# A change to a kernel

A Trainium2 kernel in Tile. Each change is traced through the code before it is run; then its result is given, and at the end why.

## The inputs

From the reference program:

~~~python
D_MODEL = 1024
BATCH = 1
SEQ = 1024
DEPTH = 1
HEAD_DIM = 64
ROPE_THETA = 10000.0
NORM_EPS = 1e-6
NEG_INF = -1e30
FORCE_SCORE = 1e9
DIFF_HEADS = 4
DIFF_VDIM = 2 * HEAD_DIM
DIFF_Q_BLOCK = 128
NSA_HEADS = 8
NSA_KV_GROUPS = 2
NSA_HPG = NSA_HEADS // NSA_KV_GROUPS
CMP_LEN = 32
CMP_STRIDE = 16
CMP_HIDDEN = 4 * HEAD_DIM
SEL_LEN = 64
SEL_TOPK = 16
WINDOW = 512
NSA_Q_BLOCK = 64
D_FF = int(math.ceil(8 * D_MODEL / 3 / 256)) * 256
DIFF_QK = DIFF_HEADS * 2 * HEAD_DIM
DIFF_V = DIFF_HEADS * DIFF_VDIM
NSA_Q = NSA_HEADS * HEAD_DIM
NSA_KV = NSA_KV_GROUPS * HEAD_DIM
NSA_GATES = 3 * NSA_HEADS
MERGE_GATES = 2 * D_MODEL
IN_SPLITS = (DIFF_QK, DIFF_QK, DIFF_V, NSA_Q, NSA_KV, NSA_KV, NSA_KV, NSA_KV, NSA_KV, NSA_KV, NSA_GATES, MERGE_GATES)
IN_DIM = sum(IN_SPLITS)
A_WIDTH = DIFF_V
B_WIDTH = NSA_HEADS * HEAD_DIM
kernel_name = "hybrid_diffattn_nsa_block"
_drawn_inputs = setup_inputs
def setup_inputs(seed: int = 0) -> dict:
    key = jax.random.key(seed)
    ks = jax.random.split(key, 22)
    def nrm(k, shape, scale):
        return jax.random.normal(k, shape, jnp.float32) * scale
    return {
        "x": nrm(ks[0], (BATCH, SEQ, D_MODEL), 1.0),
        "positions": jnp.tile(jnp.arange(SEQ, dtype=jnp.int32)[None, :], (BATCH, 1)),
        "attn_norm_g": 1.0 + nrm(ks[1], (DEPTH, D_MODEL), 0.02),
        "w_in": nrm(ks[2], (DEPTH, D_MODEL, IN_DIM), D_MODEL ** -0.5),
        "diff_lambda": nrm(ks[3], (DEPTH, 4, HEAD_DIM), 0.1),
        "diff_subln_g": 1.0 + nrm(ks[4], (DEPTH, DIFF_VDIM), 0.02),
        "cmp_pe_k": nrm(ks[5], (DEPTH, CMP_LEN, HEAD_DIM), 0.1),
        "cmp_pe_v": nrm(ks[6], (DEPTH, CMP_LEN, HEAD_DIM), 0.1),
        "cmp_k_w1": nrm(ks[7], (DEPTH, CMP_LEN * HEAD_DIM, CMP_HIDDEN), (CMP_LEN * HEAD_DIM) ** -0.5),
        "cmp_k_w2": nrm(ks[8], (DEPTH, CMP_HIDDEN, HEAD_DIM), CMP_HIDDEN ** -0.5),
        "cmp_v_w1": nrm(ks[9], (DEPTH, CMP_LEN * HEAD_DIM, CMP_HIDDEN), (CMP_LEN * HEAD_DIM) ** -0.5),
        "cmp_v_w2": nrm(ks[10], (DEPTH, CMP_HIDDEN, HEAD_DIM), CMP_HIDDEN ** -0.5),
        "w_branch_a": nrm(ks[11], (DEPTH, A_WIDTH, D_MODEL), A_WIDTH ** -0.5),
        "w_branch_b": nrm(ks[12], (DEPTH, B_WIDTH, D_MODEL), B_WIDTH ** -0.5),
        "w_out": nrm(ks[13], (DEPTH, D_MODEL, D_MODEL), D_MODEL ** -0.5),
        "ffn_norm_g": 1.0 + nrm(ks[14], (DEPTH, D_MODEL), 0.02),
        "w_gate": nrm(ks[15], (DEPTH, D_MODEL, D_FF), D_MODEL ** -0.5),
        "w_up": nrm(ks[16], (DEPTH, D_MODEL, D_FF), D_MODEL ** -0.5),
        "w_down": nrm(ks[17], (DEPTH, D_FF, D_MODEL), D_FF ** -0.5),
        "final_norm_g": 1.0 + nrm(ks[18], (D_MODEL,), 0.02),
    }
def setup_inputs(seed=0):
    import zlib
    import numpy as np
    out = dict(_drawn_inputs(seed))
    spreads = {}
    factors = {'attn_norm_g': 3.133,
     'diff_lambda': 8.0,
     'diff_subln_g': 6.299,
     'cmp_pe_k': 8.0,
     'cmp_pe_v': 3.65,
     'cmp_k_w1': 2.866,
     'cmp_k_w2': 2.907,
     'ffn_norm_g': 4.174,
     'final_norm_g': 2.9}
    for name, (base, spread) in spreads.items():
        noise = np.random.default_rng([zlib.crc32(name.encode()), seed]).standard_normal(out[name].shape)
        drawn = base * np.exp(spread * noise) if base else spread * noise
        out[name] = jnp.asarray(drawn.astype(out[name].dtype))
    for name, factor in factors.items():
        out[name] = (out[name] * factor).astype(out[name].dtype)
    return out
~~~

## The kernel

This version passes the check below. Parts that the changes do not touch are left out, as marked.

~~~python
import math
from contextlib import ExitStack
import concourse.bass as bass
import concourse.tile as tile
from concourse import mybir
from concourse._compat import with_exitstack
F32 = mybir.dt.float32
R = mybir.dt.float32r
I32 = mybir.dt.int32
BF = mybir.dt.bfloat16
AF = mybir.ActivationFunctionType
OP = mybir.AluOpType
AX = mybir.AxisListType.X
PSUM = bass.MemoryType.PSUM
S = 1024
OPTB = lambda br, j: False
SCA = lambda br, j: False
JORD = (3, 0, 2, 1)
MGF = lambda n, N: N * ((n + 1) / N) ** 1.0
TK = dict(schedule_with_timeline_sim=True)
D = 1024
NT = S // 128
KD = D // 128
HD = 64
DH = 4
NH = 8
NC = 63
DFF = 2816
NF = DFF // 128
EPS = 1e-6
BIG = 1e30
LAM_INIT = 0.8 - 0.6 * math.exp(-0.3 * 0)
QSCALE = -(HD ** -0.5)
COL_DQ, COL_DK, COL_DV, COL_NQ = 0, 512, 1024, 1536
COL_KC, COL_KS, COL_GATE, COL_MG = 2048, 2304, 2816, 2840
INV_FREQ = [1.0, 0.7498942017555237, 0.5623413324356079, 0.4216965138912201, 0.3162277638912201,
# ... lines 37 to 43 left out
def pieces(value, bits, n):
    out, rest = [], value
    for _ in range(n):
        e = math.floor(math.log2(rest)) - bits + 1
        p = math.floor(rest / 2.0 ** e) * 2.0 ** e
        out.append(p)
        rest -= p
    return out
def bcast_rows(ap, n, extra=()):
    return bass.AP(tensor=ap.tensor, offset=ap.offset, ap=[[0, 128], [1, n]])
@with_exitstack
def hybrid_block(ctx: ExitStack, tc: tile.TileContext, x, positions, attn_norm_g, w_in, diff_lambda,
                 diff_subln_g, cmp_pe_k, cmp_pe_v, cmp_k_w1, cmp_k_w2, cmp_v_w1, cmp_v_w2, w_branch_a,
                 w_branch_b, w_out, ffn_norm_g, w_gate, w_up, w_down, final_norm_g, out):
    nc = tc.nc
    V, A, G, T = nc.vector, nc.scalar, nc.gpsimd, nc.tensor
    x, out = x[0], out[0]
    w_in, w_branch_a, w_branch_b, w_out = w_in[0], w_branch_a[0], w_branch_b[0], w_out[0]
    w_gate, w_up, w_down = w_gate[0], w_up[0], w_down[0]
    mg_dram = [tc.dram_tile((128, S), F32, name="mgd%d" % i) for i in range(2 * KD)]
    ya_dram = [tc.dram_tile((128, S), F32, name="yad%d" % i) for i in range(DH)]
    def pool(name, bufs=1, **kw):
        return tc.tile_pool(name=name, bufs=bufs, reuse_waits="tile", **kw)
    const = ctx.enter_context(pool("const"))
    ident = const.tile([128, 128], F32, name="ident")
    G.memset(ident, 0.0)
    G.affine_select(ident, ident, pattern=[[-1, 128]], compare_op=OP.not_equal, fill=1.0, base=0,
                    channel_multiplier=1)
    causal = const.tile([128, 128], F32, name="causal")
    winmask = const.tile([128, 128], F32, name="winmask")
    G.memset(causal, 0.0)
    G.affine_select(causal, causal, pattern=[[-1, 128]], compare_op=OP.is_ge, fill=BIG, base=0,
                    channel_multiplier=1)
    G.memset(winmask, 0.0)
    G.affine_select(winmask, winmask, pattern=[[1, 128]], compare_op=OP.is_gt, fill=BIG, base=0,
                    channel_multiplier=-1)
    epst = const.tile([128, 1], F32, name="epst")
    V.memset(epst, EPS)
    identb = const.tile([128, 128], BF, name="identb")
    causalb = const.tile([128, 128], BF, name="causalb")
    winb = const.tile([128, 128], BF, name="winb")
    G.tensor_copy(identb, ident)
    G.tensor_copy(causalb, causal)
    G.tensor_copy(winb, winmask)
    def mm3(ps, pairs):
        n = len(pairs)
        for i, ((ah, al), (bh, bl)) in enumerate(pairs):
            T.matmul(ps, ah, bh, start=(i == 0), stop=False)
            T.matmul(ps, ah, bl, start=False, stop=False)
            last = T.matmul(ps, al, bh, start=False, stop=(i == n - 1))
        return last
    def rsqrt(pool, shape, ss, scale, name):
        a = pool.tile(shape, F32, name=name + "_a", bufs=2)
        r = pool.tile(shape, F32, name=name + "_r", bufs=2)
        t = pool.tile(shape, F32, name=name + "_t", bufs=2)
        A.activation(t, ss, AF.Sqrt, scale=scale, bias=epst)
        V.tensor_scalar(a, ss, scale, EPS, op0=OP.mult, op1=OP.add)
# ... lines 101 to 109 left out
    def norm_transpose(pool, psum, ptag, srcs, gain, dst_h, dst_l, tcol, eng=G, ubufs=2, ss=None):
        n = len(srcs)
        known = ss is not None
        if not known:
            ss = pool.tile([128, 2], F32, name="ss", bufs=2)[:, :n]
        sq = pool.tile([128, D], F32, name="sq", bufs=1) if eng is G else None
        us = [pool.tile([128, D], F32, name="u", bufs=ubufs) for _ in srcs]
        for i, src in enumerate(srcs):
            if eng is G:
                G.tensor_mul(us[i], src, gain)
            if not known:
                A.activation(sq if eng is G else us[i], src, AF.Square, accum_out=ss[:, i:i + 1])
        r = rsqrt(pool, [128, n], ss, 1.0 / D, "nrm%d" % n)
        for i, (src, u) in enumerate(zip(srcs, us)):
# ... lines 124 to 126 left out
            else:
                V.scalar_tensor_tensor(u, src, ri, gain, op0=OP.mult, op1=OP.mult)
            tp = psum.tile([128, KD, 128], F32, name=ptag, bufs=2)
            for k in range(KD):
                T.transpose(tp[:, k, :], u[:, k * 128:(k + 1) * 128], ident)
            hs = dst_h[:, :, tcol:tcol + 128]
            A.activation(hs, tp, AF.Copy)
            V.tensor_sub(dst_l[:, :, tcol:tcol + 128], tp, hs)
            tcol += 128
    att = ctx.enter_context(ExitStack())
# ... lines 137 to 140 left out
    uh = ac.tile([128, KD, S], R, name="uh")
    ul = ac.tile([128, KD, S], R, name="ul")
    ropeC = ac.tile([128, NT, 2, HD], F32, name="ropeC")
    ropeS = ac.tile([128, NT, 2, HD], F32, name="ropeS")
    nlam = ac.tile([128, 1], F32, name="nlam")
    gsub = ac.tile([128, 128], F32, name="gsub")
# ... lines 147 to 149 left out
    def tr_tile():
        return psum.tile([128, 4, 128], F32, name="tr", bufs=pcfg["tr"])
    def mm_tile(n):
        t = psum.tile([128, 512], F32, name="mm", bufs=pcfg["mm"])
        return t[:, :n]
    def s_tile():
        return psum.tile([128, 1024], F32, name="s", bufs=2)
    def chunks(w):
        return [(c, min(512, w - c)) for c in range(0, w, 512)]
    def load_weights(wp, parts, cap, rawbufs=1):
        width = sum(n for _, n in parts)
        whs, wls = [], []
        for k0 in range(0, KD, 2):
            if k0 % 4 == 0:
                raw = wp.tile([128, 4, cap], F32, name="pw_raw", bufs=rawbufs)[:, :, :width]
                c = 0
                for c0, n in parts:
                    nc.sync.dma_start(raw[:, :, c:c + n], w_in[k0 * 128:(k0 + 4) * 128, c0:c0 + n].rearrange(
                        "(k p) n -> p k n", p=128))
                    c += n
            rk = raw[:, k0 % 4:k0 % 4 + 2]
            wh = wp.tile([128, 2, cap], R, name="pw_h%d" % k0)[:, :, :width]
            wl = wp.tile([128, 2, cap], R, name="pw_l%d" % k0)[:, :, :width]
            V.tensor_copy(wh, rk)
            V.tensor_sub(wl, rk, wh)
            whs += [wh[:, 0], wh[:, 1]]
            wls += [wl[:, 0], wl[:, 1]]
        return whs, wls
    def project(w, tb, n):
        ps = mm_tile(n)
        ts = slice(tb * 128, (tb + 1) * 128)
        pst_last[0] = mm3(ps, [((uh[:, k, ts], ul[:, k, ts]), (w[0][k], w[1][k])) for k in range(KD)])
        return ps
    def rope_parts(ps, shape, C, Sn):
        n = math.prod(shape)
        v1 = work.tile([128, 256], F32, name="t1")[:, :n]
        v2 = work.tile([128, 256], F32, name="t2")[:, :n]
        if len(shape) == 3:
            v1, v2, pv = [v.rearrange("p (a b c) -> p a b c", a=shape[0], b=shape[1]) for v in (v1, v2, ps)]
        else:
            v1, v2, pv = [v.rearrange("p (a c) -> p a c", a=shape[0]) for v in (v1, v2, ps)]
        V.tensor_mul(v1, pv, C)
        V.tensor_mul(v2[..., 0:32], pv[..., 32:64], Sn[..., 0:32])
        V.tensor_mul(v2[..., 32:64], pv[..., 0:32], Sn[..., 32:64])
        return v1, v2
    def split_pair(dst, src, eng=V):
        hi = dst[..., 0, :]
        eng.tensor_copy(hi.bitcast(R), src)
        eng.tensor_sub(dst[..., 1, :], src, hi)
    def flat(ap):
        return ap.rearrange("p a b -> p (a b)")
    dwx = ExitStack()
    dw = dwx.enter_context(pool("dw"))
    def head_weights(h):
        return load_weights(dw, [(COL_DQ + h * 128, 128), (COL_DK + h * 128, 128), (COL_DV + h * 128, 128)], 384,
                            rawbufs=2)
    with pool("setup", side="right") as sp:
        posi = sp.tile([128, NT], I32, name="posi")
        nc.scalar.dma_start(posi, positions[0].rearrange("(t p) -> p t", p=128))
        xts = [sp.tile([128, D], F32, name="xt", bufs=4)]
        nc.sync.dma_start(xts[0], x[0:128, :])
        gB = sp.tile([128, D], F32, name="gB")
        nc.scalar.dma_start(gB, bcast_rows(attn_norm_g[0], D))
        warm = sp.tile([128, 1], F32, name="warm")
        V.memset(warm, 1.0)
        A.activation(warm, warm, AF.Sqrt)
        inv = sp.tile([128, 32], F32, name="inv")
        for i, f in enumerate(INV_FREQ):
            G.memset(inv[:, i:i + 1], f)
        pos = sp.tile([128, NT], F32, name="pos")
        V.tensor_copy(pos, posi)
        sh = [128, NT, 32]
        ang = sp.tile(sh, F32, name="ang")
        kk = sp.tile(sh, F32, name="kk")
        kb = sp.tile(sh, F32, name="kb")
        magic = 1.5 * 2.0 ** 23
        def cycles(dst, src):
            V.tensor_scalar(dst, src, 1.0 / (2.0 * math.pi), magic, op0=OP.mult, op1=OP.add)
            V.tensor_scalar(dst, dst, magic, None, op0=OP.subtract)
        def rope_angles():
# ... lines 230 to 251 left out
        for tbs in ((0,), (1,), (2, 3), (4, 5), (6, 7)):
            for tb in tbs:
                if tb > 0:
                    xts.append(sp.tile([128, D], F32, name="xt", bufs=4))
                    nc.sync.dma_start(xts[tb], x[tb * 128:(tb + 1) * 128, :])
            if tbs[0] == 1:
                w0 = head_weights(0)
# ... lines 259 to 262 left out
    with pool("da", bufs=2) as da, pool("mgp") as mgp:
        st = {}
        def d_project(n):
            h, i = divmod(n, NT)
            if i == 0:
                st["w"] = w0 if h == 0 else head_weights(h)
                st["kT", h] = da.tile([128, 2, S], R, name="kT")
                st["vv", h] = da.tile([128, NT, 2, 128], R, name="vv")
# ... lines 271 to 274 left out
            t1, t2 = rope_parts(ps[:, :256], (2, 2, HD), ropeC[:, i, :, None, :].to_broadcast(shp),
                                ropeS[:, i, :, None, :].to_broadcast(shp))
            A.activation(vv[:, i, 0], ps[:, 256:384], AF.Copy)
            V.tensor_sub(vv[:, i, 1], ps[:, 256:384], vv[:, i, 0])
            qd = da.tile([128, 2, 2, HD], F32, name="qd")
            for d_ in range(2):
                G.tensor_add(qd[:, :, d_], t1[:, 0], t2[:, 0])
            kf = da.tile([128, 2, HD], F32, name="kf")
            G.tensor_add(kf, t1[:, 1], t2[:, 1])
            ks = da.tile([128, 2, 2, HD], F32, name="ks")
            split_pair(ks, kf, G)
            st["qk", n] = (qd, ks)
        def d_transpose(n):
            h, i = divmod(n, NT)
            qd, ks = st.pop(("qk", n))
            tp = tr_tile()
            for c in range(2):
                T.transpose(tp[:, c], flat(qd[:, c]), ident)
                T.transpose(tp[:, 2 + c], flat(ks[:, c]), ident)
            qh = da.tile([128, 2, 128], R, name="qh")
            ql = da.tile([128, 2, 128], R, name="ql")
            A.activation(qh, tp[:, 0:2], AF.Copy)
            V.tensor_sub(ql, tp[:, 0:2], qh)
            A.activation(st["kT", h][:, :, i * 128:(i + 1) * 128], tp[:, 2:4], AF.Copy)
            st["q", n] = (qh, ql)
        def d_scores(n):
            h, i = divmod(n, NT)
            W = (i + 1) * 128
            qh, ql = st.pop(("q", n))
            kT = st["kT", h]
            mn = da.tile([128, 2], F32, name="mn")
            sm = da.tile([128, 2], F32, name="sm")
            rc = da.tile([128, 2], F32, name="rc")
            p0 = da.tile([128, S], F32, name="p0")[:, :W]
# ... lines 309 to 325 left out
        def d_values(n):
            h, i = divmod(n, NT)
            p0 = st.pop(("p", n))
            if i == 0:
                st["y", h] = (da.tile([128, NT, 128], F32, name="yraw"), da.tile([128, NT], F32, name="yss"))
            yraw, yss = st["y", h]
            o = psum.tile([128, 256], F32, name="o", bufs=1)
            parts = []
            for b0 in range(0, i + 1, 4):
# ... lines 335 to 338 left out
                ah = da.tile([128, 4, 128], R, name="ah")
                al = da.tile([128, 4, 128], R, name="al")
# ... lines 341 to 348 left out
            ot = da.tile([128, 128], F32, name="ot")
# ... lines 350 to 352 left out
        def d_norm(h):
            yraw, yss = st.pop(("y", h))
            rs = rsqrt(da, [128, NT], yss, 1.0 / 128, "sub")
            V.tensor_scalar(rs, rs, 1.0 - LAM_INIT, None, op0=OP.mult)
            for i in range(NT):
                V.scalar_tensor_tensor(yraw[:, i], yraw[:, i], rs[:, i:i + 1], gsub, op0=OP.mult, op1=OP.mult)
            nc.gpsimd.dma_start(ya_dram[h], flat(yraw))
        def lam_scalar():
            lam = da.tile([128, 4, HD], F32, name="lam", bufs=1)
            nc.gpsimd.dma_start(flat(lam), bcast_rows(diff_lambda[0], 4 * HD))
            nc.gpsimd.dma_start(gsub, bcast_rows(diff_subln_g[0], 128))
            lp = da.tile([128, 2, HD], F32, name="lp", bufs=1)
            ls = da.tile([128, 2], F32, name="ls", bufs=1)
            V.tensor_mul(lp, lam[:, 0:4:2, :], lam[:, 1:4:2, :])
            V.tensor_reduce(ls, lp, op=OP.add, axis=AX)
            A.activation(ls, ls, AF.Exp)
            V.tensor_sub(nlam, ls[:, 1:2], ls[:, 0:1])
            V.tensor_scalar(nlam, nlam, -LAM_INIT, None, op0=OP.add)
        def merge_unit(u):
            blk, half = divmod(u, 2)
            if half == 0:
                raw = mgp.tile([128, KD, 128], F32, name="mg_raw")
                wh = mgp.tile([128, KD, 128], R, name="mg_h", bufs=2)
                wl = mgp.tile([128, KD, 128], R, name="mg_l", bufs=2)
                c0 = COL_MG + blk * 128
                nc.sync.dma_start(raw, w_in[:, c0:c0 + 128].rearrange("(k p) n -> p k n", p=128))
                V.tensor_copy(wh, raw)
                V.tensor_sub(wl, raw, wh)
                st["mg"] = (wh, wl)
            wh, wl = st["mg"]
            hs = slice(half * 512, half * 512 + 512)
            with tc.issue_after(st["last"].ins):
                ps = psum.tile([128, 512], F32, name="mg", bufs=1)
                mm3(ps, [((wh[:, k], wl[:, k]), (uh[:, k, hs], ul[:, k, hs])) for k in range(KD)])
            mst = mgp.tile([128, 512], F32, name="mg_st", bufs=2)
            A.activation(mst, ps, AF.Copy)
            nc.gpsimd.dma_start(mg_dram[blk][:, hs], mst)
        N = DH * NT
        mg_done = [0]
        def mg_target(n):
            return int(MGF(n, N) + 1e-6)
        for n in range(-2, N):
# ... lines 395 to 404 left out
            if n >= 0:
                while mg_done[0] < mg_target(n):
                    merge_unit(mg_done[0])
                    mg_done[0] += 1
                if n >= NT and n % NT == 0:
                    d_norm(n // NT - 1)
        d_norm(DH - 1)
    dwx.close()
    pst.close()
# ... lines 414 to 417 left out
    gates = nks.tile([128, NT, 24], F32, name="gates")
    kC = nks.tile([128, 2, 2, HD], R, name="kC")
    vC = nks.tile([128, 2, 2, 128], R, name="vC")
    cmask = nks.tile([128, NT, HD], BF, name="cmask")
    nka = att.enter_context(pool("nka", side="right"))
    kNs, vNs = [], []
    def kv_tiles(pl, j):
        vNs.append(pl.tile([128, NT, 2, 2, HD], R, name="vN%d" % j))
        kNs.append(pl.tile([128, 2, 2, S], R, name="kN%d" % j))
# ... lines 427 to 432 left out
    pe = cp.tile([128, 2, 2, HD], F32, name="pe")
    for j, src in enumerate((cmp_pe_k, cmp_pe_v)):
        for var in range(2):
            nc.gpsimd.dma_start(pe[:, j, var, :], bass.AP(
                tensor=src.tensor, offset=src.offset + var * 16 * HD, ap=[[0, 8], [HD, 16], [1, HD]]))
    cm32 = cp.tile([128, NT, HD], F32, name="cm32")
    G.memset(cm32, 0.0)
    G.affine_select(cm32, cm32, pattern=[[128, NT], [-16, HD]], compare_op=OP.is_ge, fill=BIG, base=-31,
                    channel_multiplier=1)
    G.tensor_copy(cmask, cm32)
    xC = cp.tile([128, 2, 2, 2, 2, S // 2], R, name="xC")
    def pipelined(first, second, items, lag=1):
        buf = []
        for it in items:
            buf.append((it, first(it)))
            if len(buf) > lag:
                second(*buf.pop(0))
        for b in buf:
            second(*b)
    kst = {}
    def k_project(it):
# ... lines 454 to 458 left out
        ps = project(kst["w"], tb, 280 if kind == "c" else 256)
        sh = [128, 2, HD]
        if kind == "q":
# ... lines 462 to 464 left out
            qf = work2.tile([128, 4, HD], F32, name="xf")
            G.tensor_add(qf, t1, t2)
            qs = work2.tile([128, 4, 2, HD], F32, name="xs", bufs=4)
# ... lines 468 to 472 left out
        if kind == "kv":
            kd = work2.tile([128, 2, 2, HD], F32, name="xc")
            for d_ in range(2):
                G.tensor_add(kd[:, :, d_], t1, t2)
            vN = vNs[j]
            A.activation(vN[:, tb, :, 0], pv, AF.Copy)
            V.tensor_sub(vN[:, tb, :, 1], pv, vN[:, tb, :, 0])
            return kd
        A.activation(gates[:, tb], ps[:, 256:280], AF.Copy)
        xc = work2.tile([128, 2, 2, HD], F32, name="xc")
        G.tensor_add(xc[:, 0], t1, t2)
        A.activation(xc[:, 1], pv, AF.Copy)
        out_ = []
        for jj in range(2):
            xs = work2.tile([128, 2, 2, 2, HD], F32, name="xs", bufs=4)
# ... lines 488 to 494 left out
    def k_transpose(it, data):
        kind, j, tb = it
        ts = slice(tb * 128, (tb + 1) * 128)
        if kind == "q":
            tp = tr_tile()
            for b in range(4):
                T.transpose(tp[:, b], flat(data[:, b]), ident)
            A.activation(qN[:, j * 4:j * 4 + 4, ts], tp, AF.Copy)
        elif kind == "kv":
            tp = tr_tile()
            for g in range(2):
                T.transpose(tp[:, g], flat(data[:, g]), ident)
            kN = kNs[j]
            A.activation(kN[:, 0, :, ts], tp[:, 0:2], AF.Copy)
            V.tensor_sub(kN[:, 1, :, ts], tp[:, 0:2], kN[:, 0, :, ts])
        else:
            for jj in range(2):
                tp = tr_tile()
                for g in range(2):
                    for var in range(2):
                        T.transpose(tp[:, g * 2 + var], flat(data[jj][:, g, var]), ident)
                hs_ = slice(tb * 64, tb * 64 + 64)
                for par in range(2):
                    rows = slice(par * 64, par * 64 + 64)
                    hi = xC[rows, 0, jj, :, :, hs_].rearrange("p v g t -> p g v t")
                    src = tp[rows, :, par::2].rearrange("p (g v) t -> p g v t", g=2)
                    A.activation(hi, src, AF.Copy)
                    V.tensor_sub(xC[rows, 1, jj, :, :, hs_].rearrange("p v g t -> p g v t"), src, hi)
    pipelined(k_project, k_transpose, [("c", 0, tb) for tb in range(NT)] + [("kv", 0, tb) for tb in range(NT)])
    for j, (w1, w2) in enumerate(((cmp_k_w1, cmp_k_w2), (cmp_v_w1, cmp_v_w2))):
        hc = mm_tile(256)[:127]
        w1v = w1[0].rearrange("(m p) n -> p m n", p=128)
        w2s = cp.tile([128, 2, 2, HD], F32, name="w2s")
        for r in range(2):
            nc.gpsimd.dma_start(w2s[:, :, r], w2[0].rearrange("(f p) n -> p f n", p=128))
        for mc in range(0, 16, 4):
            raw = cp.tile([128, 4, 256], F32, name="w1_raw", bufs=2)
            wh = cp.tile([128, 4, 256], R, name="w1_h", bufs=2)
            wl = cp.tile([128, 4, 256], R, name="w1_l", bufs=2)
            nc.sync.dma_start(raw, w1v[:, mc:mc + 4, :])
            A.activation(wh, raw, AF.Copy)
            V.tensor_sub(wl, raw, wh)
            for b in range(4):
                m = mc + b
                sv = [flat(xC[:, v, j, m // 8])[:, m % 8 + (m // 8) * 8:m % 8 + (m // 8) * 8 + 8 * 126 + 1:8]
                      for v in range(2)]
                T.matmul(hc, sv[0], wh[:, b], start=(m == 0), stop=False)
                T.matmul(hc, sv[0], wl[:, b], start=False, stop=False)
                T.matmul(hc, sv[1], wh[:, b], start=False, stop=(m == 15))
        hs = cp.tile([128, 256], F32, name="hs")
        A.activation(hs[:127], hc, AF.Silu)
        hT = cp.tile([128, 2, 128], F32, name="hT")
        tp = tr_tile()
        for f in range(2):
            T.transpose(tp[:, f, :127], hs[:127, f * 128:(f + 1) * 128], ident[:127, :127])
        V.memset(hT, 0.0)
        V.tensor_copy(hT[:, :, 0:63], tp[:, 0:2, 0:63])
        V.tensor_copy(hT[:, :, 64:127], tp[:, 0:2, 64:127])
        if j == 0:
            kp = mm_tile(128)
            for f in range(2):
                T.matmul(kp, flat(w2s[:, f]), hT[:, f], start=(f == 0), stop=(f == 1))
            kp = kp.rearrange("p (a b) -> p a b", a=2)
            V.tensor_copy(kC[:, 0], kp)
            V.tensor_sub(kC[:, 1], kp, kC[:, 0])
        else:
            V.memset(vC.bitcast(F32), 0.0)
            hd = cp.tile([128, 2, 2, HD], F32, name="hd")
            for g in range(2):
# ... lines 564 to 566 left out
                for f in range(2):
                    T.matmul(vp, flat(hd[:, f]), w2s[:, f, 0], start=(f == 0), stop=(f == 1))
                for par in range(2):
                    rows = slice(par * 64, par * 64 + 64)
                    V.tensor_copy(vC[rows, g, par, 0:64], vp[rows])
                    V.tensor_sub(vC[rows, g, par, 64:128], vp[rows], vC[rows, g, par, 0:64])
# ... lines 573 to 575 left out
    qN = nkb.tile([128, NH, S], R, name="qN")
# ... lines 577 to 584 left out
    ybT = ybp.enter_context(pool("yb")).tile([128, NH // 2, S], F32, name="ybT")
    yap = ybp.enter_context(pool("ya"))
    ya = [yap.tile([128, DH, S], R, name="ya%d" % i) for i in range(2)]
    def ya_transpose(h):
        yr = yap.tile([128, NT, 128], F32, name="yr")
        nc.sync.dma_start(flat(yr), ya_dram[h])
        for i0 in (0, 4):
            tp = tr_tile()
            for b in range(4):
                T.transpose(tp[:, b], yr[:, i0 + b], ident)
            dst = [y[:, h, i0 * 128:i0 * 128 + 512] for y in ya]
            A.activation(dst[0], flat(tp), AF.Copy)
            V.tensor_sub(dst[1], flat(tp), dst[0])
    with pool("na", bufs=2) as na:
        nst = {}
        sh8 = [128, NH, HD]
        def n_cmp(j):
            for a in range(2):
                i = 2 * j + a
                ts = slice(i * 128, (i + 1) * 128)
                cs = s_tile()[:, :512]
                T.matmul(cs, identb, cmask[:, i:i + 1, :].to_broadcast(sh8), start=True, stop=False)
                for h in range(NH):
                    for v in range(2):
                        T.matmul(cs[:, h * 64:h * 64 + 64], qN[:, h, ts], kC[:, v, h // 4], start=False,
                                 stop=(h == NH - 1 and v == 1))
                cs = cs.rearrange("p (a b) -> p a b", a=NH)
                pc = na.tile(sh8, F32, name="pc", bufs=8)
                cst = na.tile([128, NH], F32, name="cst")
                V.tensor_reduce(cst, cs, op=OP.min, axis=AX)
                V.tensor_sub(pc, cs, cst[:, :, None].to_broadcast(sh8))
                A.activation(pc, pc, AF.Exp, scale=-1.0)
                V.tensor_reduce(cst, pc, op=OP.add, axis=AX)
                V.reciprocal(cst, cst)
                V.tensor_mul(cst, cst, gates[:, i, 0:8])
                if i == 0:
                    G.affine_select(cst, cst, pattern=[[0, NH]], compare_op=OP.is_ge, fill=0.0, base=-31,
                                    channel_multiplier=1)
                G.tensor_mul(pc, pc, cst[:, :, None].to_broadcast(sh8))
                nst["pc", j, a] = pc
        def n_scores(u):
            j, h, br = u
            g = h // 4
            pb = []
            sm = na.tile([128, 2], F32, name="sm", bufs=4)
            for a in range(2):
                i = 2 * j + a
                k0 = 0 if br == 0 else max(0, i - 4)
                W = (i + 1 - k0) * 128
                s_ = s_tile()
                qv = qN[:, h, i * 128:(i + 1) * 128]
                for c0, n in chunks(W):
                    for v in range(2):
                        if v == 1:
                            if c0 + n == W:
                                T.matmul(s_[:, W - 128:W], identb, causalb, start=False, stop=False)
                            if c0 == 0 and br == 1 and i >= 4:
                                T.matmul(s_[:, 0:128], identb, winb, start=False, stop=False)
                        T.matmul(s_[:, c0:c0 + n], qv, kNs[br][:, v, g, k0 * 128 + c0:k0 * 128 + c0 + n],
                                 start=(v == 0), stop=(v == 1))
                mn = na.tile([128, 1], F32, name="mn", bufs=4)
                V.tensor_reduce(mn, s_[:, :W], op=OP.min, axis=AX)
                p = na.tile([128, S if br == 0 else 640], F32, name="p%d" % br, bufs=3)[:, :W]
                A.activation(p, s_[:, :W], AF.Exp, bias=mn, scale=-1.0, accum_out=sm[:, a:a + 1])
                pb.append((p, k0))
            V.reciprocal(sm, sm)
            V.tensor_mul(sm, sm, gates[:, 2 * j:2 * j + 2, (br + 1) * 8 + h])
            for a in range(2):
                p = pb[a][0]
                if SCA(br, j):
                    A.activation(p, p, AF.Copy, scale=sm[:, a:a + 1])
                else:
                    G.tensor_mul(p, p, sm[:, a:a + 1].to_broadcast([128, p.shape[1]]))
            nst["p", u] = pb
        def n_values(u):
            j, h, br = u
            g = h // 4
            i0, i1 = 2 * j, 2 * j + 1
            pb = nst.pop(("p", u))
            if br == 0:
                total = 2 * (1 + (i1 + 1) + (i1 - max(0, i0 - 4) + 1))
                nst["o"] = [mm_tile(256), 0, total]
                if h % 2 == 0:
                    tp = tr_tile()
                    for a in range(2):
                        T.transpose(tp[:, a], flat(nst["pc", j, a][:, h:h + 2]), ident)
                    ch = na.tile([128, 2, 128], R, name="ch")
                    cl = na.tile([128, 2, 128], R, name="cl")
                    A.activation(ch, tp[:, 0:2], AF.Copy)
                    V.tensor_sub(cl, tp[:, 0:2], ch)
                    nst["c"] = (ch, cl)
            ost = nst["o"]
            def av(lhsT, rhs, q0, q1):
                o, done, total = ost
                T.matmul(o[:, q0:q1], lhsT, rhs, start=(done == 0), stop=(done == total - 1))
                ost[1] += 1
            def flush():
                if "todo" in nst:
                    nst.pop("todo")()
            def after_cmp(h=h, g=g, c=nst["c"]):
                for t in c:
                    av(vC[:, g, h % 2], flat(t), 0, 256)
            for b0 in range(pb[0][1], i1 + 1, 4):
                nb = min(4, i1 + 1 - b0)
                ph = na.tile([128, 4, 2, 128], R, name="ph", bufs=2)
                pl = na.tile([128, 4, 2, 128], R, name="pl", bufs=2)
                for a, i in enumerate((i0, i1)):
                    p, k0 = pb[a]
                    bs = [b for b in range(b0, b0 + nb) if k0 <= b <= i]
                    if not bs:
                        continue
                    tp = tr_tile()
                    for b in bs:
                        T.transpose(tp[:, b - b0], p[:, (b - k0) * 128:(b - k0 + 1) * 128], ident)
                    sl = slice(bs[0] - b0, bs[-1] - b0 + 1)
                    if OPTB(br, j):
                        pf = na.tile([128, 4, 128], F32, name="pf", bufs=3)
                        A.activation(pf[:, sl], tp[:, sl], AF.Copy)
                        V.tensor_copy(ph[:, sl, a], pf[:, sl])
                        G.tensor_sub(pl[:, sl, a], pf[:, sl], ph[:, sl, a])
                    else:
                        A.activation(ph[:, sl, a], tp[:, sl], AF.Copy)
                        V.tensor_sub(pl[:, sl, a], tp[:, sl], ph[:, sl, a])
                flush()
                if br == 0 and b0 == 0:
                    after_cmp()
                def go(b0=b0, nb=nb, ph=ph, pl=pl):
                    for b in range(b0, b0 + nb):
                        q0 = 0 if b <= i0 else 128
                        q1 = 256 if b >= pb[1][1] else 128
                        for pt in (ph, pl):
                            av(flat(vNs[br][:, b, g]), flat(pt[:, b - b0])[:, q0:q1], q0, q1)
                nst["todo"] = go
            if br == 1:
                def fin(o=ost[0], go=nst["todo"]):
                    go()
                    assert ost[1] == ost[2]
                    r0 = (h % 2) * 64
                    ot = na.tile([64, 256], F32, name="ot")
                    A.activation(ot, o[64:128], AF.Copy)
                    V.tensor_add(ybT[r0:r0 + 64, h // 2, i0 * 128:i0 * 128 + 256], o[0:64], ot)
                nst["todo"] = fin
        blocks = [(hp, j) for hp in range(NH // 2) for j in JORD]
        units = [(j, 2 * hp + e, br) for hp, j in blocks for e in range(2) for br in range(2)]
        n_cmp(JORD[0])
        n_scores(units[0])
        for n, u in enumerate(units):
            if n + 1 < len(units):
                n_scores(units[n + 1])
            n_values(u)
            blk, r = divmod(n, 4)
            if r == 1 and blk + 1 < len(JORD):
                nst.pop("todo")()
                n_cmp(JORD[blk + 1])
            if r == 1 and blk in (5, 7, 9, 11):
                ya_transpose((blk - 5) // 2)
        if "todo" in nst:
            nst.pop("todo")()
    att.close()
    mres = ctx.enter_context(ExitStack())
    mT = mres.enter_context(pool("mT", side="right")).tile([128, 2, KD, S], R, name="mT")
    wop = mres.enter_context(pool("wo", side="right"))
    NW = 256
    def load_wo(ch):
        whs, wls = [], []
        for k0 in range(0, KD, 2):
            if k0 % 4 == 0:
                raw = wop.tile([128, 4, NW], F32, name="wo_raw")
                nc.sync.dma_start(raw, w_out[k0 * 128:(k0 + 4) * 128, ch * NW:(ch + 1) * NW].rearrange(
                    "(k p) n -> p k n", p=128))
            rk = raw[:, k0 % 4:k0 % 4 + 2]
            wh = wop.tile([128, 2, NW], R, name="wo_h%d" % k0)
            wl = wop.tile([128, 2, NW], R, name="wo_l%d" % k0)
            V.tensor_copy(wh, rk)
            V.tensor_sub(wl, rk, wh)
            whs += [wh[:, 0], wh[:, 1]]
            wls += [wl[:, 0], wl[:, 1]]
        return whs, wls
    def load_ffn_weights(pl, nm, src, f, bufs):
        raw = pl.tile([128, KD, 128], F32, name=nm + "r", bufs=1)
        nc.sync.dma_start(raw, src[:, f * 128:(f + 1) * 128].rearrange("(k p) n -> p k n", p=128))
        wh = pl.tile([128, KD, 128], R, name=nm + "h", bufs=bufs)
        wl = pl.tile([128, KD, 128], R, name=nm + "l", bufs=bufs)
        V.tensor_copy(wh, raw)
        V.tensor_sub(wl, raw, wh)
        return wh, wl
    with pool("br") as br, pool("brp", space=PSUM) as bp:
        yb = [br.tile([128, NH // 2, S], R, name="yb%d" % i) for i in range(2)]
        for hp in range(NH // 2):
            V.tensor_copy(yb[0][:, hp], ybT[:, hp])
            V.tensor_sub(yb[1][:, hp], ybT[:, hp], yb[0][:, hp])
        for dm in range(KD):
            ws = []
            for nm, src in (("wa", w_branch_a), ("wb", w_branch_b)):
                raw = br.tile([128, 4, 128], F32, name=nm + "_r", bufs=1)
                nc.sync.dma_start(raw, src[:, dm * 128:(dm + 1) * 128].rearrange("(k p) n -> p k n", p=128))
                wh = br.tile([128, 4, 128], R, name=nm + "_h", bufs=2)
                wl = br.tile([128, 4, 128], R, name=nm + "_l", bufs=2)
                V.tensor_copy(wh, raw)
                V.tensor_sub(wl, raw, wh)
                ws.append((wh, wl))
            sg = br.tile([128, 2, S], F32, name="sg", bufs=2)
            for b in range(2):
                nc.sync.dma_start(sg[:, b], mg_dram[b * KD + dm])
            A.activation(sg, sg, AF.Sigmoid)
            for half in range(2):
                hs = slice(half * 512, half * 512 + 512)
                for b, yy in enumerate((ya, yb)):
                    ps = bp.tile([128, 512], F32, name="br", bufs=4)
                    mm3(ps, [((ws[b][0][:, k], ws[b][1][:, k]), (yy[0][:, k, hs], yy[1][:, k, hs]))
                             for k in range(4)])
                    V.tensor_mul(sg[:, b, hs], sg[:, b, hs], ps)
                V.tensor_add(sg[:, 0, hs], sg[:, 0, hs], sg[:, 1, hs])
                V.tensor_copy(mT[:, 0, dm, hs], sg[:, 0, hs])
                V.tensor_sub(mT[:, 1, dm, hs], sg[:, 0, hs], mT[:, 0, dm, hs])
        wo = load_wo(0)
    ybp.close()
    hres = ctx.enter_context(pool("hres"))
    hx = hres.tile([128, NT, D], F32, name="hx")
    u2 = hres.tile([128, 2, KD, S], R, name="u2")
    ff0 = ctx.enter_context(pool("ff0"))
    wg0 = load_ffn_weights(ff0, "w0", w_gate, 0, 1)
    with pool("op") as op, pool("opp", space=PSUM) as pp:
        gF = op.tile([128, D], F32, name="gF")
        nc.sync.dma_start(gF, bcast_rows(ffn_norm_g[0], D))
        for tb in range(NT):
            nc.sync.dma_start(hx[:, tb], x[tb * 128:(tb + 1) * 128, :])
        junk = op.tile([128, NW], F32, name="junk")
        ssp = op.tile([128, NT, D // NW], F32, name="ssp")
        sst = op.tile([128, NT], F32, name="sst")
        for ch in range(D // NW):
            if ch > 0:
                wo = load_wo(ch)
            for tb in range(NT):
                ts = slice(tb * 128, (tb + 1) * 128)
                ps = pp.tile([128, 512], F32, name="wo", bufs=4)[:, :NW]
                mm3(ps, [((mT[:, 0, k, ts], mT[:, 1, k, ts]), (wo[0][k], wo[1][k])) for k in range(KD)])
                hsl = hx[:, tb, ch * NW:(ch + 1) * NW]
                V.tensor_add(hsl, hsl, ps)
# ... lines 824 to 829 left out
    with pool("ff") as ff, pool("ffp", space=PSUM) as fp:
        gO = ff.tile([128, D], F32, name="gO")
        nc.sync.dma_start(gO, bcast_rows(final_norm_g, D))
        def gate_up(f):
            cs = slice(f * 128, (f + 1) * 128)
            ws = []
            ws.append(wg0 if f == 0 else load_ffn_weights(ff, "wg", w_gate, f, 2))
            ws.append(load_ffn_weights(ff, "wu", w_up, f, 2))
            raw = ff.tile([128, D], F32, name="wdr", bufs=1)
            nc.sync.dma_start(raw, w_down[cs, :])
            dh = ff.tile([128, D], R, name="wdh", bufs=2)
            dl = ff.tile([128, D], R, name="wdl", bufs=2)
            V.tensor_copy(dh, raw)
            V.tensor_sub(dl, raw, dh)
            hh = ff.tile([128, S], R, name="hh", bufs=2)
            hl = ff.tile([128, S], R, name="hl", bufs=2)
            for half in range(2):
                hs = slice(half * 512, half * 512 + 512)
                pgu = []
                for b in range(2):
                    ps = fp.tile([128, 512], F32, name="gu%d" % b, bufs=2)
                    wh, wl = ws[b]
                    mm3(ps, [((wh[:, k], wl[:, k]), (u2[:, 0, k, hs], u2[:, 1, k, hs])) for k in range(KD)])
                    pgu.append(ps)
                sl = ff.tile([128, 512], F32, name="sl", bufs=2)
                A.activation(sl, pgu[0], AF.Silu)
                V.tensor_mul(sl, sl, pgu[1])
                V.tensor_copy(hh[:, hs], sl)
                V.tensor_sub(hl[:, hs], sl, hh[:, hs])
            return hh, hl, dh, dl
        def down(sts, last):
            for tb in range(NT):
                ts = slice(tb * 128, (tb + 1) * 128)
                for c in range(2):
                    cs = slice(c * 512, c * 512 + 512)
                    ps = fp.tile([128, 512], F32, name="dn", bufs=4)
                    mm3(ps, [((hh[:, ts], hl[:, ts]), (dh[:, cs], dl[:, cs])) for hh, hl, dh, dl in sts])
                    V.tensor_add(hx[:, tb, cs], hx[:, tb, cs], ps)
                if last:
                    sq = ff.tile([128, D], F32, name="sq", bufs=1)
                    y = ff.tile([128, D], F32, name="y", bufs=2)
                    ss = ff.tile([128, 1], F32, name="ss", bufs=2)
                    A.activation(sq, hx[:, tb], AF.Square, accum_out=ss)
                    r = rsqrt(ff, [128, 1], ss, 1.0 / D, "fin")
                    if tb in (0, 2, 4):
                        G.tensor_mul(y, hx[:, tb], gO)
                        A.activation(y, y, AF.Copy, scale=r)
                    else:
                        V.scalar_tensor_tensor(y, hx[:, tb], r, gO, op0=OP.mult, op1=OP.mult)
                    nc.sync.dma_start(out[ts, :], y)
        sts = []
        for f in range(NF):
# ... lines 882 to 885 left out
_INS = ["x", "positions", "attn_norm_g", "w_in", "diff_lambda", "diff_subln_g", "cmp_pe_k", "cmp_pe_v",
        "cmp_k_w1", "cmp_k_w2", "cmp_v_w1", "cmp_v_w2", "w_branch_a", "w_branch_b", "w_out", "ffn_norm_g",
        "w_gate", "w_up", "w_down", "final_norm_g"]
def kernel(**inputs):
# ... lines 890 to 894 left out
    for name in _INS:
        a = np.ascontiguousarray(inputs[name])
        arrays[f"in_{name}_dram"] = a
        args.append(nc.dram_tensor(f"in_{name}_dram", a.shape, mybir.dt.from_np(a.dtype),
                                   kind="ExternalInput").ap())
    args.append(nc.dram_tensor("out_0_dram", (1, S, D), F32, kind="ExternalOutput").ap())
# ... lines 901 to 905 left out
~~~

## The check

Each version is built for the chip and then run in the instruction-level simulator with its race detector on. The run must end, and the outputs must be finite and agree with the reference within bounds. A version can fail by a data race, a semaphore race, a deadlock, NaN or inf, wrong values, a read of memory that it has not written, or a refusal by the build. The simulator fills memory that was never written with NaN and refuses most reads of bytes that still belong to an earlier tile. Tile gives a tile its slot at its first write; tiles of one tag take their slots in the order in which the code first writes them, while other ready work may be reordered; a deadlock over slots is found when the kernel is built. The race detector takes semaphore waits and drains, with what follows from them, as order. Queue order serves between TensorE's matmuls and transposes, except in the row-tile case below; on another engine it does not order a compute instruction's write after an earlier compute instruction's read, whatever the distance. It also counts as data races, when nothing orders them, two engines on one PSUM bank and 32-partition quadrant, reads included; two matmuls from different row tiles of one tiling mode into one bank and quadrant; and two Pool instructions in which different Q7 cores both read or both write the same 16 partitions, the cores being counted from each operand's start partition. A wait on an engine's compute instruction covers its earlier compute instructions. Most reads of SBUF or PSUM bytes last written under another tensor's name are refused, padding included.

## Change 1, to the kernel above

~~~diff
--- before.py
+++ after.py
@@ -61,6 +61,7 @@
     w_in, w_branch_a, w_branch_b, w_out = w_in[0], w_branch_a[0], w_branch_b[0], w_out[0]
     w_gate, w_up, w_down = w_gate[0], w_up[0], w_down[0]
     mg_dram = [tc.dram_tile((128, S), F32, name="mgd%d" % i) for i in range(2 * KD)]
+    ba_dram = [tc.dram_tile((128, S), F32, name="bad%d" % i) for i in range(KD)]
     ya_dram = [tc.dram_tile((128, S), F32, name="yad%d" % i) for i in range(DH)]
     def pool(name, bufs=1, **kw):
         return tc.tile_pool(name=name, bufs=bufs, reuse_waits="tile", **kw)
@@ -596,6 +597,23 @@
             A.activation(dst[0], flat(tp), AF.Copy)
             V.tensor_sub(dst[1], flat(tp), dst[0])
     with pool("na", bufs=2) as na:
+        def branch_a(u):
+            dm, half = divmod(u, 2)
+            if half == 0:
+                raw = na.tile([128, DH, 128], F32, name="wa_r", bufs=1)
+                wh = na.tile([128, DH, 128], R, name="wa_h", bufs=2)
+                wl = na.tile([128, DH, 128], R, name="wa_l", bufs=2)
+                nc.sync.dma_start(raw, w_branch_a[:, dm * 128:(dm + 1) * 128].rearrange("(k p) n -> p k n", p=128))
+                V.tensor_copy(wh, raw)
+                V.tensor_sub(wl, raw, wh)
+                nst["wa"] = (wh, wl)
+            wh, wl = nst["wa"]
+            hs = slice(half * 512, half * 512 + 512)
+            ps = flat(tr_tile())
+            mm3(ps, [((wh[:, k], wl[:, k]), (ya[0][:, k, hs], ya[1][:, k, hs])) for k in range(DH)])
+            bst = na.tile([128, 512], F32, name="ba_st", bufs=1)
+            A.activation(bst, ps, AF.Copy)
+            nc.gpsimd.dma_start(ba_dram[dm][:, hs], bst)
         nst = {}
         sh8 = [128, NH, HD]
         def n_cmp(j):
@@ -609,7 +627,7 @@
                         T.matmul(cs[:, h * 64:h * 64 + 64], qN[:, h, ts], kC[:, v, h // 4], start=False,
                                  stop=(h == NH - 1 and v == 1))
                 cs = cs.rearrange("p (a b) -> p a b", a=NH)
-                pc = na.tile(sh8, F32, name="pc", bufs=8)
+                pc = na.tile(sh8, F32, name="pc", bufs=2)
                 cst = na.tile([128, NH], F32, name="cst")
                 V.tensor_reduce(cst, cs, op=OP.min, axis=AX)
                 V.tensor_sub(pc, cs, cst[:, :, None].to_broadcast(sh8))
@@ -724,20 +742,22 @@
                     A.activation(ot, o[64:128], AF.Copy)
                     V.tensor_add(ybT[r0:r0 + 64, h // 2, i0 * 128:i0 * 128 + 256], o[0:64], ot)
                 nst["todo"] = fin
-        blocks = [(hp, j) for hp in range(NH // 2) for j in JORD]
+        blocks = [(hp, j) for j in range(NT // 2) for hp in range(NH // 2)]
         units = [(j, 2 * hp + e, br) for hp, j in blocks for e in range(2) for br in range(2)]
-        n_cmp(JORD[0])
+        n_cmp(0)
         n_scores(units[0])
         for n, u in enumerate(units):
             if n + 1 < len(units):
                 n_scores(units[n + 1])
             n_values(u)
             blk, r = divmod(n, 4)
-            if r == 1 and blk + 1 < len(JORD):
+            if r == 1 and blk % 4 == 3 and blk < 12:
                 nst.pop("todo")()
-                n_cmp(JORD[blk + 1])
-            if r == 1 and blk in (5, 7, 9, 11):
-                ya_transpose((blk - 5) // 2)
+                n_cmp(blk // 4 + 1)
+            if n < 8 and n % 2 == 1:
+                ya_transpose(n // 2)
+            if r == 3:
+                branch_a(blk)
         if "todo" in nst:
             nst.pop("todo")()
     att.close()
@@ -775,7 +795,7 @@
             V.tensor_sub(yb[1][:, hp], ybT[:, hp], yb[0][:, hp])
         for dm in range(KD):
             ws = []
-            for nm, src in (("wa", w_branch_a), ("wb", w_branch_b)):
+            for nm, src in (("wb", w_branch_b),):
                 raw = br.tile([128, 4, 128], F32, name=nm + "_r", bufs=1)
                 nc.sync.dma_start(raw, src[:, dm * 128:(dm + 1) * 128].rearrange("(k p) n -> p k n", p=128))
                 wh = br.tile([128, 4, 128], R, name=nm + "_h", bufs=2)
@@ -786,12 +806,15 @@
             sg = br.tile([128, 2, S], F32, name="sg", bufs=2)
             for b in range(2):
                 nc.sync.dma_start(sg[:, b], mg_dram[b * KD + dm])
+            bat = br.tile([128, S], F32, name="bat", bufs=2)
+            nc.sync.dma_start(bat, ba_dram[dm])
             A.activation(sg, sg, AF.Sigmoid)
+            G.tensor_mul(sg[:, 0], sg[:, 0], bat)
             for half in range(2):
                 hs = slice(half * 512, half * 512 + 512)
-                for b, yy in enumerate((ya, yb)):
+                for b, yy in ((1, yb),):
                     ps = bp.tile([128, 512], F32, name="br", bufs=4)
-                    mm3(ps, [((ws[b][0][:, k], ws[b][1][:, k]), (yy[0][:, k, hs], yy[1][:, k, hs]))
+                    mm3(ps, [((ws[0][0][:, k], ws[0][1][:, k]), (yy[0][:, k, hs], yy[1][:, k, hs]))
                              for k in range(4)])
                     V.tensor_mul(sg[:, b, hs], sg[:, b, hs], ps)
                 V.tensor_add(sg[:, 0, hs], sg[:, 0, hs], sg[:, 1, hs])
~~~

### Trace

1. The hunks in order.
   - `ba_dram`: eight new DRAM tiles of (128, S) in F32.
   - `branch_a(u)`: new tags `wa_r`, `wa_h`, `wa_l`, `ba_st` in `na`. It takes a PSUM tile of tag `tr`, reads `ya[0]` and `ya[1]`, and writes `ba_dram`.
   - `pc` goes from `bufs=8` to `bufs=2`.
   - The unit order becomes j-major. `n_cmp`, `ya_transpose` and `branch_a` get new trigger conditions.
   - The merge stage drops the `wa` weights, adds the tile `bat` loaded from `ba_dram[dm]`, multiplies `sg[:, 0]` by it on Pool, and runs matmuls only for branch b with `ws[0]`.

2. `ba_dram`. Writer: `nc.gpsimd.dma_start(ba_dram[dm][:, hs], bst)`. Reader: `nc.sync.dma_start(bat, ba_dram[dm])`. There are 16 blocks and `r == 3` occurs once in each, so `branch_a` gets u = 0..15. That gives dm = 0..7 with half 0 and half 1, so every column of all eight tiles is written before `br` opens. These are tiles like `mg_dram`, so Tile tracks the write-to-read dependency and waits on the DMA's completion. Coverage is full.

3. Operands of `branch_a`. `raw` is [128, 4, 128] F32, and the view of `w_branch_a` (512 rows, 128 columns) gives [128, 4, 128]. `wh[:, k]` is 128 by 128 and `ya[0][:, k, hs]` is 128 by 512. `flat(tr_tile())` is [128, 512] F32, which is 2 KiB. The Trainium skill's PSUM page limits one matmul output to one bank of 512 fp32, and this fits. `mm3` starts with `start=True` at the first of 12 matmuls, so old bits of the bank are cleared. ACT evacuates to SBUF and Pool only issues the DMA from SBUF, so no engine touches a memory it cannot reach. `nst` is assigned after the `def` but before the first call, so the closure resolves.

4. Space in `na`. The additions per partition are 2 KiB for `wa_r`, 4 KiB each for `wa_h` and `wa_l`, and 2 KiB for `ba_st`: 12 KiB. `pc` is 8 × 64 × 4 = 2 KiB per slot, and six slots go: 12 KiB. The net is zero. In `br`, `bat` adds 8 KiB while `wa_r`, `wa_h` and `wa_l` give back 2 + 4 + 4 = 10 KiB. No growth remains.

5. `pc` with two slots: can `n_cmp(j + 1)` need a slot that is still read later in trace order? For j = 0 the blocks are 0..3, with hp = 0..3. The reads are `T.transpose(tp[:, a], flat(nst["pc", j, a][:, h:h + 2]), ident)`, only for br = 0 and even h: h = 0, 2, 4, 6. The last one is at block 3, r = 0. `n_cmp(1)` runs at block 3, r = 1, after `n_values` of that unit. The two slots are therefore released by instructions already traced, and the two new tiles a = 0, 1 take them. Block 7 gives `n_cmp(2)` and block 11 gives `n_cmp(3)`; `blk < 12` excludes block 15. h = 7 uses `nst["c"]`, not `pc`. No cycle arises.

6. `todo`. At r = 1 the unit has br = 1, so `nst["todo"]` is `fin` and the pop before `n_cmp` finds it. The next `flush` checks `"todo" in nst`. The count `total` depends on i0 and i1 within one unit pair, and the pair br = 0, br = 1 of one h stays adjacent in the new order. The accumulation group is intact.

7. `ya`: are all bytes that `branch_a` reads written before it? The writer is `dst = [y[:, h, i0 * 128:i0 * 128 + 512] for y in ya]` in `ya_transpose(h)`, which fills only plane h. The reader is `ya[0][:, k, hs]`, `ya[1][:, k, hs]` for k in `range(DH)`, planes 0 to 3. Trips by hand:
   - n = 1: r = 1; `n < 8 and n % 2 == 1` holds; `ya_transpose(0)` writes plane 0.
   - n = 3: `ya_transpose(1)` writes plane 1; then r = 3 with blk = 0, so `branch_a(0)` runs with dm = 0, half = 0, hs = 0..511. It reads planes 0, 1, 2 and 3.
   - n = 5: `ya_transpose(2)` writes plane 2.
   - n = 7: `ya_transpose(3)` writes plane 3, then `branch_a(1)` runs.

   So at n = 3 the matmuls for k = 2 and k = 3 read columns 0..511 of planes 2 and 3 of `ya0` and `ya1`, which nothing has written.

8. Could anything earlier fill those planes? The tiles come from `ya = [yap.tile([128, DH, S], R, name="ya%d" % i) for i in range(2)]`, and the printed code has no memset on them. Their only writers are the two lines in `ya_transpose`. Could the scheduler move the later writes ahead? Tile derives dependencies from trace order, so the writes at n = 5 and n = 7 are later writes over bytes read at n = 3: they must wait for the reads, not precede them. The old code read `ya` only in the `br` stage, after all four transposes, so it had no such order to respect.

9. What the matmul meets. The tile's slot exists through the write of plane 0, but planes 2 and 3 hold either fill NaN or bytes last written under an earlier tile's name. Either way the read is of memory not written under this name. NaN in `ba_dram` would follow only if the read were let through.

10. The merge stage. `G.tensor_mul(sg[:, 0], sg[:, 0], bat)` follows the Sigmoid, with SBUF operands only. The half loop with b = 1 multiplies `sg[:, 1, hs]` by the PSUM result, then adds `sg[:, 0, hs]`. `ws[0]` is now the `wb` pair, which matches `yb`. Tile orders Pool against DVE on `sg`. The arithmetic equals the old one.

11. Weighing. Slots, space, merge arithmetic and DRAM coverage hold. The one fault is certain on every schedule: `branch_a(0)` at n = 3 precedes `ya_transpose(2)` and `ya_transpose(3)`. The forecast is a failure first met as a read of unwritten bytes of `ya0`, with NaN as the less likely label.

Verdict before the run: it reads memory that it has not written, or goes out of bounds (chance of passing: 3 in 100).

### Result

The version read memory that it had not written, or went out of bounds.

~~~text
RuntimeError: Attempt to read data for sbuf tensor ya0_6887 (id: 943) accessed memory that's potentially conflicting with
  - uh_117 (line 142, id: 13)
~~~

## Trying a fix

Step 7 found this fault: `ya0_6887` (id 943) is `ya[0]`, whose planes 2 and 3 `branch_a(0)` reads unwritten. Their bytes last belonged to `uh_117` (id 13, line 142). All four `ya_transpose` calls must precede the first `branch_a`; calling them earlier keeps all sixteen branch units.

~~~diff
--- before.py
+++ after.py
@@ -755,6 +755,6 @@
                 nst.pop("todo")()
                 n_cmp(blk // 4 + 1)
-            if n < 8 and n % 2 == 1:
-                ya_transpose(n // 2)
+            if n < 4:
+                ya_transpose(n)
             if r == 3:
                 branch_a(blk)
~~~

Calls at n = 0, 1, 2 and 3 fill planes 0 to 3 of both `ya` tiles, and the call at n = 3 stands before `branch_a(0)`. No tile, tag or slot count is added. Two calls now follow units with br = 0, but each `tr` tile is read out at once and no pending `go` holds one. The remaining risk is a second fault in the merge stage, which the stopped run had not reached; its arithmetic and coverage look sound. Chance of passing: 90 in 100.

The patched version passed the check.

The passing run confirms that the four transposes at n = 0 to 3 cure the fault, and shows no second fault behind it in the merge stage; the patched version was not run on a chip. The patch keeps all sixteen `branch_a` units where the change put them, and gives up only the spacing of the `ya_transpose` calls at every second unit. Another place to mend is the `r == 3` trigger, which could start `branch_a` with the call at n = 7, after `ya_transpose(3)`; blocks 1 to 15 then give only fifteen calls, so the sixteenth unit needs a call of its own.

## Why change 1 failed

The rule is the check's own: most reads of SBUF or PSUM bytes last written under another tensor's name are refused, and the read of `ya0` here is one of them. Tile keeps a later write behind an earlier read of the same bytes, so no schedule could have helped. The starting kernel was protected because it read `ya` only in the `br` stage, after every transpose.

A chip would be harmed, by the code: the matmuls would take leftover data for half the attention branch's heads, so `ba_dram[0]` columns 0 to 511 would be wrong (not run).

The trace in hindsight. Step 7 decided it: the hand trip at n = 3 shows two planes filled and four read. Step 9 left open what planes 2 and 3 held, "either fill NaN or bytes last written under an earlier tile's name"; the result settles this for the reported read, since `uh` is named. Recounted: 16 blocks give u = 0 to 15; `na` gains 2 + 4 + 4 + 2 = 12 KiB and `pc` gives back six slots of 2 KiB; `br` gains 8 and returns 10 KiB. The patched version leaves those lines alone, so its pass bears out the space and slot steps (4, 5) as far as fitting and building go, and the merge stage of step 10 as well.

To carry over. When a consumer is moved into a loop that still produces its input piece by piece, list the trip that writes each piece and the trips that read, and check that each read covers only pieces already written.
